# A change to a kernel

A Trainium2 kernel in raw Bass for eight cores. Each change is traced through the code before it is run; then its result is given, and at the end why.

## The inputs

From the reference program:

~~~python
D_MODEL = 1024
BATCH = 8
SEQ = 2048
DEPTH = 1
DEC_BATCH = 128
DEC_SEQ = 8
PAST_LEN = 8192
WINDOW = 128
A_HEADS = 8
A_KV_HEADS = 2
A_HEAD_DIM = 64
A_GROUP = A_HEADS // A_KV_HEADS
B_HEADS = 4
B_KEY_DIM = 128
B_VAL_DIM = 128
CONV_W = 4
DN_CHUNK = 64
CONV_DIM = B_HEADS * (2 * B_KEY_DIM + B_VAL_DIM)
D_FF = 2816
EPS = 1e-6
IN_SIZES = (A_HEADS * A_HEAD_DIM, A_KV_HEADS * A_HEAD_DIM, A_KV_HEADS * A_HEAD_DIM,
            CONV_DIM, B_HEADS * B_VAL_DIM, B_HEADS, B_HEADS, D_MODEL, D_MODEL)
IN_DIM = sum(IN_SIZES)
def setup_inputs(seed: int = 0) -> dict:
    key = jax.random.key(seed)
    ks = iter(jax.random.split(key, 32))
    def nrm(shape, scale=1.0):
        return scale * jax.random.normal(next(ks), shape, jnp.float32)
    def gain(n):
        return 1.0 + 0.02 * nrm((DEPTH, n))
    win_buf = min(WINDOW, PAST_LEN)
    dt = jnp.exp(jax.random.uniform(next(ks), (DEPTH, B_HEADS), jnp.float32, math.log(1e-3), math.log(1e-1)))
    return {
        'x_prompt': nrm((BATCH, SEQ, D_MODEL)),
        'x_sample': nrm((DEC_BATCH, DEC_SEQ, D_MODEL)),
        'cache_swa_k': nrm((DEPTH, DEC_BATCH, win_buf, A_KV_HEADS, A_HEAD_DIM)),
        'cache_swa_v': nrm((DEPTH, DEC_BATCH, win_buf, A_KV_HEADS, A_HEAD_DIM)),
        'state_conv': nrm((DEPTH, DEC_BATCH, CONV_W - 1, CONV_DIM)),
        'state_delta': nrm((DEPTH, DEC_BATCH, B_HEADS, B_KEY_DIM, B_VAL_DIM), 0.1),
        'ffn1_norm_pre': gain(D_MODEL),
        'ffn1_norm_post': gain(D_MODEL),
        'ffn1_w_up': nrm((DEPTH, D_MODEL, 2 * D_FF), D_MODEL ** -0.5),
        'ffn1_w_down': nrm((DEPTH, D_FF, D_MODEL), D_FF ** -0.5),
        'mix_norm_pre': gain(D_MODEL),
        'mix_norm_post': gain(D_MODEL),
        'w_in': nrm((DEPTH, D_MODEL, IN_DIM), D_MODEL ** -0.5),
        'attn_sinks': nrm((DEPTH, A_HEADS)),
        'conv_w': nrm((DEPTH, CONV_W, CONV_DIM), CONV_W ** -0.5),
        'dn_a_log': jnp.log(jax.random.uniform(next(ks), (DEPTH, B_HEADS), jnp.float32, 1.0, 16.0)),
        'dn_dt_bias': jnp.log(jnp.expm1(dt)),
        'dn_out_norm': gain(B_VAL_DIM),
        'w_branch_a': nrm((DEPTH, A_HEADS * A_HEAD_DIM, D_MODEL), (A_HEADS * A_HEAD_DIM) ** -0.5),
        'w_branch_b': nrm((DEPTH, B_HEADS * B_VAL_DIM, D_MODEL), (B_HEADS * B_VAL_DIM) ** -0.5),
        'w_out': nrm((DEPTH, D_MODEL, D_MODEL), D_MODEL ** -0.5),
        'ffn2_norm_pre': gain(D_MODEL),
        'ffn2_norm_post': gain(D_MODEL),
        'ffn2_w_up': nrm((DEPTH, D_MODEL, 2 * D_FF), D_MODEL ** -0.5),
        'ffn2_w_down': nrm((DEPTH, D_FF, D_MODEL), D_FF ** -0.5),
    }
~~~

## The kernel

This version passes the check below. Parts that the changes do not touch are left out, as marked.

~~~python
import numpy as np
import concourse.bass as bass
import concourse.mybir as mybir
from concourse.bass_utils import run_bass_kernel_spmd
F32 = mybir.dt.float32
BF16 = mybir.dt.bfloat16
AF = mybir.ActivationFunctionType
ALU = mybir.AluOpType
AX = mybir.AxisListType
D = 1024
DFF = 2816
NCORE = 8
EPS = 1e-6
NEG = -1e30
CF_NAMES = ['ident', 'ones', 'U_p', 'SL_p', 'U_s', 'SL_s']
CB_NAMES = ['ident', 'ones', 'negid', 'alpha', 'MB_p', 'm_prev', 'm_cur', 'm_prev0', 'm_cur0']
CS_NAMES = ['MB_s', 'BM', 'ms00', 'ms01', 'ms10', 'ms11', 'ms20', 'ms21', 'ms30', 'ms31']
CF = {n: i for i, n in enumerate(CF_NAMES)}
CB = {n: i for i, n in enumerate(CB_NAMES)}
CS = {n: i for i, n in enumerate(CS_NAMES)}
# ... lines 21 to 31 left out
    def by(self, *key):
        assert self.counted.get(key, self.value + self.step) == self.value + self.step, key
        self.value += self.step
        self.counted[key] = self.value
        return self.sem, self.step
    def at(self, *key):
        assert key in self.counted or not self.all_counted, (self.sem.name, key)
        return self.sem, self.counted.get(key, self.step)
# ... lines 40 to 45 left out
    def wait_ge(self, sem, value):
        if self.known.get(sem.name, 0) < value:
            self.known[sem.name] = value
            self.e.wait_ge(sem, value)
# ... lines 50 to 52 left out
        self.at = at
# ... lines 54 to 62 left out
def make_consts():
# ... lines 64 to 73 left out
    cf = np.stack([np.asarray(c[n], np.float32) for n in CF_NAMES], axis=1)
# ... lines 75 to 96 left out
    return [np.ascontiguousarray(a) for a in (cf, cb, cs)]
# ... lines 98 to 111 left out
def C(k, n):
    return k.cf[:, CF[n], :]
# ... lines 114 to 119 left out
def declare(nc, counted):
    k = Shared()
    k.nc, k.sig = nc, {}
# ... lines 123 to 127 left out
    k.cache_k, k.cache_v = din('cache_k', [16, 128, 128]), din('cache_v', [16, 128, 128])
    k.st_conv, k.st_delta = din('st_conv', [48, 1536]), din('st_delta', [16, 4, 128, 128])
    k.cf_d, k.cb_d = din('cf_in', [128, len(CF_NAMES), 128]), din('cb_in', [128, len(CB_NAMES), 128])
    k.cs_d = din('cs_in', [128, len(CS_NAMES), 128])
# ... lines 132 to 134 left out
    k.w_down = [din('w_down1', [128, 22, D]), din('w_down2', [128, 22, D])]
# ... lines 136 to 140 left out
    k.nk_s, k.nv_s = dout('nk_s', [16, 128, 128]), dout('nv_s', [16, 128, 128])
# ... lines 142 to 150 left out
    k.cf, k.cb = r.put('cf', [len(CF_NAMES), 128], F32), r.put('cb', [len(CB_NAMES), 128], BF16)
# ... lines 152 to 156 left out
    k.wup, k.wdn = r.put('wup', [22, 2, 8, 128], BF16), r.put('wdn', [22, D], BF16)
# ... lines 158 to 191 left out
    k.S, k.tmpS = r.put('S', [4, 128], F32), r.put('tmpS', [4, 128], F32)
# ... lines 193 to 212 left out
    k.nmax, k.rden, k.Obf = r.put('nmax', [8], F32), r.put('rden', [8], F32), r.put('Obf', [512], BF16)
    k.oast = r.put('oast', [2, 4, 128], BF16)
    k.obst = r.put('obst', [2, 4, 128], BF16)
    k.cvout, k.kvout = r.put('cvout', [1536], F32), r.put('kvout', [256], F32)
    last = r.at
    r = Region(nc, sam, W + 135168)
    k.cvd, k.qr, k.rdS = r.put('cvd', [16, 2, 128], BF16), r.put('qr', [4, 128], BF16), r.put('rdS', [512], F32)
    r = Region(nc, last, end)
    k.ck, k.kcT, k.vdup = r.put('ck', [16, 128], BF16), r.put('kcT', [16, 128], BF16), r.put('vdup', [2, 128], BF16)
    r = Region(nc, last, end)
    k.qz = r.put('qz', [16, 128], BF16)
    r = Region(nc, sam, W + 135168)
    k.scraw = r.put('scraw', [1536], F32)
    r = Region(nc, sam, W + 135168)
    k.Sst, k.Ssb = r.put('Sst', [16, 128], F32), r.put('Ssb', [16, 128], BF16)
    r = Region(nc, last, end)
    k.Zk, k.kdm = r.put('Zk', [16 * 136], BF16), r.put('kdm', [16, 128], BF16)
    r = Region(nc, W, pend)
    k.wgate, k.wbr = r.put('wgate', [16, 8, 128], BF16), r.put('wbr', [16, 4, 128], BF16)
    k.wo = r.put('wo', [8, D], BF16)
    r = Region(nc, W + 90112, W + 135168)
    k.hC = [r.put('hC%d' % i, [4, 8, 128], BF16) for i in range(2)]
    k.oaC = [r.put('oaC%d' % i, [4, 4, 128], BF16) for i in range(2)]
    k.obC = [r.put('obC%d' % i, [4, 4, 128], BF16) for i in range(2)]
    r = Region(nc, fence, end)
    k.mT = [r.put('mT%d' % i, [8, 512], BF16) for i in range(2)]
    k.sga = [r.put('sga%d' % i, [512], F32) for i in range(2)]
    k.sgb = [r.put('sgb%d' % i, [512], F32) for i in range(2)]
# ... lines 241 to 247 stand in the diff
        for i in range(2):
            sig('%s%d' % (name, i), 16)
    for j in range(11):
        sig('wup_in%d' % j, 16)
    for j in range(4):
        sig('wdn_in%d' % j, 16)
        sig('wfm_in%d' % j, 16)
        sig('wmrg_in%d' % j, 16)
    for name in (
            'small_exp', 'sq', 'root', 'sg', 'ssq2', 'pe_free', 'stc', 'silu', 'l2ln', 'rn', 'soft_a', 'd2s', 'eg', 'kdsc', 'nt',
            'pt', 'xs', 'sbf', 'osq', 'oln', 'orn', 'p_exp', 'ptA', 'oa', 'kct', 'sgate',
            'negA', 'sinks', 'recip', 'hb', 'hT', 'actT', 'r_sum', 'post', 'soft_v', 'spec', 'sct', 'conv_s', 'conv', 'kqv', 'nn',
            'qkd', 'kdec', 'pw', 'yw', 'vnew', 'tmps', 's_new', 'oz', 'nmax', 'ptD', 'rden', 'onorm', 'oaS', 'mm', 'state',
            'zero', 'x_add', 'hist_in', 'hist_out', 'sqb', 'ug', 'd2b', 'd2i', 'y0', 'qd', 'kde', 'sqq', 'ob', 'kz', 'vz', 'qz',
            'cvz', 'ssb', 'zk', 'kdm', 'mT',
            'tr', 'g_mm', 'u_mm', 'out_mm', 'dense', 'sct_tr', 'l2_mm', 'dec_mm', 'gq', 'dn_tr', 'lvl_mm', 'scan_mm', 'att_mm',
            'gate_mm'):
        sig(name)
    return k
def weave(*lists):
    out = [((i + 0.5) / len(x), n, v) for n, x in enumerate(lists) for i, v in enumerate(x)]
    return [v for _, _, v in sorted(out, key=lambda y: y[:2])]
def next_tiles(groups, gi, i):
    if gi + 1 >= len(groups):
        return []
    n, m = len(groups[gi]), len(groups[gi + 1])
    base = sum(len(g) for g in groups[:gi + 1])
# ... lines 275 to 277 left out
def proj_units(gi):
# ... lines 279 to 284 left out
    for i, t in enumerate(MIX_GROUPS[gi]):
# ... lines 286 to 291 left out
def mixer_plan():
    plan = proj_units(0)
    plan.insert(6, ('mtr',))
    sample = ['dec', 'ck', 'kkt', 'a0', 'ntr', 'b0', 'l1', 'c0', 'l2', 'a1', 'l3', 'b1', 'l4', 'c1', 'l5', 'l6', 'yl', 'ss0', 'ss1', 'ss2',
# ... lines 296 to 298 left out
    for gi in range(2, 5):
# ... lines 300 to 325 left out
    gi = 0 if d == 0 else 1 + (d - 1) // 4
# ... lines 327 to 336 left out
def pe_norm_transposes(q, k, w, places):
    S = k.sig
    for j, n in enumerate(places):
        q.wait_ge(*S['hb'].at(w, n))
        if j == 0 and n > 0:
            q.wait_ge(*S['hT'].at(w, n - 1))
        if j >= 2:
            q.wait_ge(*S['hT'].at(w, places[j - 2]))
        pe_transpose(q, k, w, n, j % 2, k.hb[:, n % 2, :])
def up_order(w, gi):
    return (list(range(16, 22)) + list(range(16))) if w == 2 and gi == 0 else list(range(22))
def pe_ffn(q, k, w):
    e, S = q.e, k.sig
    for gi, tiles in enumerate(FFN_GROUPS):
# ... lines 351 to 353 left out
        for i, j in enumerate(up_order(w, gi)):
# ... lines 355 to 367 left out
            x.then_inc(*S['g_mm'].by(w, gi, i))
# ... lines 369 to 375 left out
        for i in range(nt):
# ... lines 377 to 382 left out
            for hh in range(2):
                for j in range(22):
                    if gi == 0 and i == 0 and hh == 0 and j in (0, 6, 12, 17):
                        q.wait_ge(*S['wdn_in%d' % (0, 6, 12, 17).index(j)].at(w))
                    x = e.matmul(bank(k, b + hh), lhsT=k.actT[:, j, i * 128:(i + 1) * 128], rhs=k.wdn[:, j, hh * 512:(hh + 1) * 512],
                                 start=(j == 0), stop=(j == 21))
                x.then_inc(*S['out_mm'].by(w, n, hh))
            pe_norm_transposes(q, k, w, next_tiles(FFN_GROUPS, gi, i))
# ... lines 391 to 397 left out
    S = k.sig
# ... lines 399 to 404 left out
    e, S = q.e, k.sig
    kind, gi, u = p[0], p[1], p[-1]
# ... lines 407 to 440 left out
def pe_attention(q, k, d, step):
    e, S = q.e, k.sig
    gi, i, sl = where(d)
    g = int(step[1]) if step != 'od' else 0
    rows = slice(g * 64, (g + 1) * 64)
    if step[0] == 'a':
# ... lines 447 to 475 left out
        else:
            q.wait_ge(*S['qz'].at())
            q.wait_ge(*S['cs_in'].at())
# ... lines 479 to 528 left out
def pe_cache_keys(q, k):
    e, S = q.e, k.sig
    q.wait_ge(*S['ck_in'].at())
    for half in range(2):
        for b8 in range(8):
            x = e.transpose(out=bank16(k, 2 + half)[:, hcol(b8)], in_=k.ck[:, half * 8 + b8, :], identity=Cb(k, 'ident'))
        x.then_inc(*S['att_mm'].by('kc', half))
def pe_prep(q, k, d, step):
    e, S = q.e, k.sig
    gi, i, sl = where(d)
    sfx = '_s' if d == 0 else '_p'
    if step == 'dec':
# ... lines 541 to 546 left out
        if d == 0:
            q.wait_ge(*S['cs_in'].at())
# ... lines 549 to 595 left out
    e, S = q.e, k.sig
# ... lines 597 to 605 left out
    e, S = q.e, k.sig
    gi, i, sl = where(d)
# ... lines 608 to 641 left out
    e, S = q.e, k.sig
# ... lines 643 to 647 left out
    e, S = q.e, k.sig
# ... lines 649 to 653 left out
    q.wait_ge(*S['ssb'].at(h))
    q.wait_ge(*S['zk'].at(h))
    e.matmul(k.ps[:, 7, hcol(h)], lhsT=k.KQV[0][:, 0, h, 2, :], rhs=Cb(k, 'negid'), start=True, stop=False)
    for b in range(16):
        x = e.matmul(k.ps[:, 7, hcol(h)], lhsT=zk(k, b), rhs=k.Ssb[:, b, :], start=False, stop=(b == 15))
    x.then_inc(*S['scan_mm'].by('x', 0, h))
    q.wait_ge(*S['xs'].at(0, h))
    e.matmul(k.ps[:, 6, hcol(h)], lhsT=k.WT[:, h, :], rhs=k.Xs[:, h, :], start=True, stop=True).then_inc(*S['scan_mm'].by('v', 0, h))
    q.wait_ge(*S['qd'].at(0))
    for b in range(16):
        cols = slice(8 * b, 8 * b + 8)
        e.matmul(k.ps[:, 7, h * 128 + 8 * b:h * 128 + 8 * b + 8], lhsT=k.Ssb[:, b, :], rhs=k.qd[0][:, h, cols],
                 start=(b == 0), stop=False)
    q.wait_ge(*S['vnew'].at(0, h))
    x = e.matmul(k.ps[:, 7, hcol(h)], lhsT=k.vnew[:, h, :], rhs=k.QKd[0][:, h, :], start=False, stop=True)
    x.then_inc(*S['scan_mm'].by('o', 0, h))
    q.wait_ge(*S['kdm'].at(h))
    if h > 0:
        q.wait_ge(*S['state'].at(h - 1))
    for b in range(16):
        x = e.matmul(k.ps[:, 2 + b // 4, hcol(b % 4)], lhsT=k.kdm[:, b, :], rhs=k.vnew[:, h, :], start=True, stop=True)
    x.then_inc(*S['scan_mm'].by('k', 0, h))
def zk(k, b):
    return k.Zk[:, b * 128:(b + 1) * 128]
UNIT = {}
for _p in PLAN:
    if _p[0] in ('pk', 'pq', 'tm', 'conv', 'pz', 'l2', 'spec'):
        UNIT[_p[:-1]] = _p[-1]
# ... lines 682 to 687 stand in the diff
            ch = half * 6 + c6
            x = q.e.transpose(out=k.ps[:, 2 + half, c6 * 48:(c6 + 1) * 48], in_=k.scraw[0:48, hcol(ch)],
                              identity=C(k, 'ident')[0:48, 0:48])
        x.then_inc(*S['sct_tr'].by(half))
    for p in PLAN:
        if p[0] == 'mtr':
            q.wait_ge(*S['post'].at(0, 16))
            pe_mixer_transpose(q, k, 16, 6)
        elif p[0] == 'D':
            step, d = p[1], p[2]
            if step == 'ck':
                q.wait_ge(*S['sct'].at(1))
                pe_cache_keys(q, k)
            elif step in PREP:
                if d == 0 and step == 'dec':
                    q.wait_ge(*S['hT'].at('m', 16))
                pe_prep(q, k, d, step)
            elif step in ATT:
                if d == 0 and step == 'a0':
                    q.wait_ge(*S['kct'].at(1))
                pe_attention(q, k, d, step)
            elif step[:2] == 'ss':
                pe_scan_sample(q, k, int(step[2]))
            elif d == 0:
                if step == 'sn':
                    pe_scan_norm(q, k, 0)
            else:
                pe_scan(q, k, d, step)
        elif p[0] not in ('silu', 'soft'):
            pe_project(q, k, p)
def pe_merge(q, k):
    e, S = q.e, k.sig
    q.wait_ge(*S['oln'].at(16))
    hu = 0
    for gi, tiles in enumerate(MIX_GROUPS):
        nt, sl = len(tiles), gi % 2
        T = nt * 128
        q.wait_ge(*S['hC_in%d' % sl].at(gi))
        for c8 in range(8):
            if gi == 0:
                q.wait_ge(*S['wmrg_in%d' % (c8 // 2)].at(1))
            for half in range(2):
                b = (hu % 3) * 2
                if hu >= 3:
                    q.wait_ge(*S['mm'].at(hu - 3))
                for c in range(8):
                    x = e.matmul(bank(k, b, T), lhsT=k.wgate[:, 2 * c8 + half, c, :], rhs=k.hC[sl][:, 0:nt, c, :],
                                 start=(c == 0), stop=(c == 7))
                x.then_inc(*S['gate_mm'].by('g', hu))
                if c8 == 0:
                    q.wait_ge(*S['oC_in%d' % sl].at(gi, 1))
                src = k.oaC[sl] if half == 0 else k.obC[sl]
                for c in range(4):
                    x = e.matmul(bank(k, b + 1, T), lhsT=k.wbr[:, 2 * c8 + half, c, :], rhs=src[:, 0:nt, c, :],
                                 start=(c == 0), stop=(c == 3))
                x.then_inc(*S['gate_mm'].by('b', hu))
# ... lines 744 to 753 stand in the diff
    q.wait_ge(*S['wo_in'].at())
    q.wait_ge(*S['mT'].at(gi, 7))
    if gi < 4 or i < 2:
        if n > 0:
            q.wait_ge(*S['post'].at(1, n - 1) if gi < 4 or i == 0 else S['mm'].at(79))
    else:
        q.wait_ge(*S['post'].at(1, n - 2))
    for hh in range(2):
        for c in range(8):
            x = e.matmul(bank(k, b + hh), lhsT=k.mT[gi % 2][:, c, i * 128:(i + 1) * 128], rhs=k.wo[:, c, hh * 512:(hh + 1) * 512],
                         start=(c == 0), stop=(c == 7))
        x.then_inc(*S['out_mm'].by(1, n, hh))
def pe_program(e, k):
    q = Engine(e)
    S = k.sig
    q.wait_ge(*S['cb_in'].at())
    q.wait_ge(*S['const_in'].at('last'))
    pe_norm_transposes(q, k, 0, [0, 1, 2, 3])
    pe_ffn(q, k, 0)
    pe_mixer(q, k)
    pe_merge(q, k)
    pe_ffn(q, k, 2)
def act_norm(q, k, w, n):
    e, S = q.e, k.sig
    s = n % 2
    q.wait_ge(*S['Xn_in%d' % s].at(w, n))
    q.wait_ge(*S['sq'].so_far())
    e.activation(out=k.sqj[:, :], in_=k.Xn[:, s, :], func=AF.Square, accum_out=k.ssq[:, s:s + 1]).then_inc(*S['sq'].by(w, n))
    q.wait_ge(*S['sq'].at(w, n))
    if n >= 2:
        q.wait_ge(*S['hb'].at(w, n - 2))
    e.activation(out=k.rstd[:, s:s + 1], in_=k.ssq[:, s:s + 1], func=AF.Sqrt, bias=EPS, scale=1.0 / D).then_inc(*S['root'].by(w, n))
def act_mixer_norm(q, k, n):
    e, S = q.e, k.sig
# ... lines 788 to 796 left out
    e, S = q.e, k.sig
# ... lines 798 to 805 left out
def act_ffn(q, k, w):
    e, S = q.e, k.sig
    for gi, tiles in enumerate(FFN_GROUPS):
        n0, nt = first(FFN_GROUPS, gi), len(tiles)
        T = nt * 128
        for i in range(22):
            q.wait_ge(*S['g_mm'].at(w, gi, i))
# ... lines 813 to 819 left out
        for i in range(nt):
            for m in next_tiles(FFN_GROUPS, gi, i):
                act_norm(q, k, w, m)
# ... lines 823 to 826 left out
    e, S = q.e, k.sig
    kind, gi, u = p[0], p[1], p[-1]
# ... lines 829 to 877 left out
    e, S = q.e, k.sig
# ... lines 879 to 897 left out
    e, S = q.e, k.sig
# ... lines 899 to 908 left out
def act_step(q, k, step, d):
    e, S = q.e, k.sig
    gi, i, sl = where(d)
# ... lines 912 to 968 left out
        if d >= 2:
            q.wait_ge(*S['oa_out%d' % p].at(d - 2))
        e.copy(out=k.oast[:, p, :, :], in_=bank16(k, 2)[:, 0:512].rearrange("p (c n) -> p c n", n=128)).then_inc(*S['oa'].by(d))
    elif step == 'ck':
        for half in range(2):
            q.wait_ge(*S['att_mm'].at('kc', half))
            e.copy(out=k.kcT[:, half * 8:(half + 1) * 8, :],
                   in_=bank16(k, 2 + half).rearrange("p (b n) -> p b n", n=128)).then_inc(*S['kct'].by(half))
    elif step[:2] == 'ss':
        h = int(step[2])
        q.wait_ge(*S['scan_mm'].at('x', 0, h))
        e.copy(out=k.Xs[:, h, :], in_=k.ps[:, 7, hcol(h)]).then_inc(*S['xs'].by(0, h))
def act_merge(q, k):
    e, S = q.e, k.sig
    hu = 0
    for gi, tiles in enumerate(MIX_GROUPS):
        T = len(tiles) * 128
        for c8 in range(8):
            x = c8 % 2
            if c8 >= 2:
                q.wait_ge(*S['mT'].at(gi, c8 - 2))
            elif gi > 0:
                q.wait_ge(*S['mT'].at(gi - 1, 6 + c8))
            for half in range(2):
                q.wait_ge(*S['gate_mm'].at('g', hu))
                dst = k.sga[x] if half == 0 else k.sgb[x]
                e.activation(out=dst[:, 0:T], in_=bank(k, (hu % 3) * 2, T), func=AF.Sigmoid).then_inc(*S['sgate'].by(hu))
# ... lines 996 to 1008 stand in the diff
    q.wait_ge(*S['const_in'].at('last'))
    e.activation(out=k.negA[:, :], in_=k.smallp[:, 0:4], func=AF.Exp).then_inc(*S['small_exp'].by())
    for n in range(4):
        act_norm(q, k, 0, n)
    act_ffn(q, k, 0)
    for p in PLAN:
        if p[0] == 'mtr':
            act_mixer_norm(q, k, 16)
        elif p[0] == 'D':
            if p[1] == 'dec' and p[2] == 0:
                q.wait_ge(*S['zero'].at())
            act_step(q, k, p[1], p[2])
        elif p[0] == 'silu':
            act_silu(q, k, p[1], p[2])
        elif p[0] == 'soft':
            act_soft(q, k, p[1])
        else:
            act_project(q, k, p)
    act_merge(q, k)
    act_ffn(q, k, 2)
def dve_hb(q, k, w, n):
    e, S = q.e, k.sig
    s = n % 2
    q.wait_ge(*S['root'].at(w, n))
    e.reciprocal(out=k.rstd[:, s:s + 1], in_=k.rstd[:, s:s + 1]).then_inc(*S['recip'].by(w, n))
    q.wait_ge(*S['recip'].at(w, n))
    if n >= 2:
        q.wait_ge(*S['tr'].at(w, n - 2))
    e.tensor_scalar(out=k.hb[:, s, :], in0=k.Xn[:, s, :], scalar1=k.rstd[:, s:s + 1], scalar2=None,
                    op0=ALU.mult).then_inc(*S['hb'].by(w, n))
def dve_evict(q, k, w, n, place, bankno):
    e, S = q.e, k.sig
    q.wait_ge(*S['tr'].at(w, n))
    e.tensor_tensor(out=k.hT[:, :, place * 128:(place + 1) * 128], in0=bank16(k, bankno).rearrange("p (c n) -> p c n", n=128),
                    in1=bc(k.gpreT[:, w, :].unsqueeze(2), [128, 8, 128]), op=ALU.mult).then_inc(*S['hT'].by(w, n))
def dve_mixer_hb(q, k, n):
    e, S = q.e, k.sig
# ... lines 1046 to 1053 left out
    e, S = q.e, k.sig
# ... lines 1055 to 1060 left out
def dve_post(q, k, ph, n, b):
    e, S = q.e, k.sig
    q.wait_ge(*S['ssq2'].at(ph, n, 1))
    q.wait_ge(*S['post'].so_far())
    e.tensor_tensor(out=k.r1[:, :], in0=k.ss2[:, 0:1], in1=k.ss2[:, 1:2], op=ALU.add).then_inc(*S['r_sum'].by(ph, n))
    q.wait_ge(*S['root'].at('p', ph, n))
    e.reciprocal(out=k.r1[:, :], in_=k.r1[:, :]).then_inc(*S['recip'].by('p', ph, n))
    q.wait_ge(*S['recip'].at('p', ph, n))
    q.wait_ge(*S['gpost_in'].at(ph))
    if n > 0:
        q.wait_ge(*S['x_add'].at(ph, n - 1))
    for hh in range(2):
        x = e.scalar_tensor_tensor(out=k.tmp[:, hh * 512:(hh + 1) * 512], in0=bank(k, b + hh), scalar=k.r1[:, 0:1],
                                   in1=k.gpost[:, hh * 512:(hh + 1) * 512], op0=ALU.mult, op1=ALU.mult)
    x.then_inc(*S['post'].by(ph, n))
def dve_ffn(q, k, w):
    e, S = q.e, k.sig
    for gi, tiles in enumerate(FFN_GROUPS):
        n0, nt = first(FFN_GROUPS, gi), len(tiles)
        T = nt * 128
        for i, j in enumerate(up_order(w, gi)):
# ... lines 1082 to 1089 left out
        for i in range(nt):
# ... lines 1091 to 1093 left out
            for m in new[:2]:
                dve_hb(q, k, w, m)
            if w == 0 and i >= 1:
                dve_mixer_hb(q, k, n - 1)
            dve_post(q, k, w, n, 6 if i % 2 == 0 else 4)
            for x, m in enumerate(new):
                dve_evict(q, k, w, m, m - m0, x % 2)
                if x + 2 < len(new):
                    dve_hb(q, k, w, new[x + 2])
# ... lines 1103 to 1105 left out
CONV_NO = {c: i for i, c in enumerate(CONV_ORDER)}
def dve_conv(q, k, p):
    e, S = q.e, k.sig
    gi, ch, u = p[1], p[2], p[3]
# ... lines 1110 to 1129 left out
    e, S = q.e, k.sig
# ... lines 1131 to 1156 left out
def dve_spec(q, k, p):
    e, S = q.e, k.sig
    gi, i, m, u = p[1:]
    q.wait_ge(*S['dense'].at(u))
    if gi > 0:
        q.wait_ge(*S['small_out'].at('sample'))
# ... lines 1163 to 1168 left out
    e, S = q.e, k.sig
# ... lines 1170 to 1175 left out
def dve_step(q, k, step, d):
    e, S = q.e, k.sig
    gi, i, sl = where(d)
# ... lines 1179 to 1240 left out
    elif step[0] == 'c' and step != 'ck':
# ... lines 1242 to 1255 left out
    e, S = q.e, k.sig
# ... lines 1257 to 1263 left out
            q.wait_ge(*S['att_mm'].at('o', d - 1))
        e.tensor_tensor(out=k.Obf[:, g * 256:(g + 1) * 256].rearrange("p (c n) -> p c n", n=64), in0=O[:, :, 0:64],
                        in1=bc(k.rden[:, g * 4:(g + 1) * 4].unsqueeze(2), [128, 4, 64]), op=ALU.mult).then_inc(*S['onorm'].by(d, g))
        return
    if g == 1:
        q.wait_ge(*S['oaS'].at(0))
    e.reciprocal(out=k.rdS[:, :], in_=bank(k, 2)).then_inc(*S['rden'].by(d, g))
    q.wait_ge(*S['rden'].at(d, g))
    for c in range(4):
        h = g * 4 + c
        rows = slice((h % 2) * 64, (h % 2) * 64 + 64)
        x = e.tensor_tensor(out=k.oast[rows, 0, h // 2, :].rearrange("p (b t) -> p b t", t=8),
                            in0=k.ps[rows, 3, :].rearrange("p (b x t) -> p b x t", x=4, t=8)[:, :, c, :],
                            in1=k.rdS[rows, :].rearrange("p (b x t) -> p b x t", x=4, t=8)[:, :, c, :], op=ALU.mult)
    x.then_inc(*S['oaS'].by(g))
def dve_merge(q, k):
    e, S = q.e, k.sig
    hu = 0
    for gi, tiles in enumerate(MIX_GROUPS):
        T = len(tiles) * 128
        for c8 in range(8):
            x = c8 % 2
            for half in range(2):
                q.wait_ge(*S['gate_mm'].at('b', hu))
                q.wait_ge(*S['sgate'].at(hu))
                dst = k.sga[x] if half == 0 else k.sgb[x]
                e.tensor_tensor(out=dst[:, 0:T], in0=bank(k, (hu % 3) * 2 + 1, T), in1=dst[:, 0:T],
                                op=ALU.mult).then_inc(*S['mm'].by(hu))
# ... lines 1292 to 1306 stand in the diff
    q.wait_ge(*S['const_in'].at('last'))
    e.tensor_copy(out=k.shl[:, 0, :], in_=k.smallp[:, 8:16])
    e.tensor_copy(out=k.sks[:, 0, :], in_=k.smallp[:, 20:22]).then_inc(*S['sinks'].by('high'))
    q.wait_ge(*S['sinks'].at('high'))
    e.tensor_tensor(out=k.shl[:, 1, :], in0=k.smallp[:, 8:16], in1=k.shl[:, 0, :], op=ALU.subtract)
    e.tensor_tensor(out=k.sks[:, 1, :], in0=k.smallp[:, 20:22], in1=k.sks[:, 0, :], op=ALU.subtract).then_inc(*S['sinks'].by())
    q.wait_ge(*S['small_exp'].at())
    e.tensor_scalar(out=k.negA[:, :], in0=k.negA[:, :], scalar1=-1.0, scalar2=None, op0=ALU.mult).then_inc(*S['negA'].by())
    new = [0, 1, 2, 3]
    for m in new[:2]:
        dve_hb(q, k, 0, m)
    for m in new:
        dve_evict(q, k, 0, m, m, m % 2)
        if m + 2 < 4:
            dve_hb(q, k, 0, m + 2)
    dve_ffn(q, k, 0)
    for half in range(2):
        q.wait_ge(*S['sct_tr'].at(half))
        e.tensor_copy(out=k.scT[:, half * 6:(half + 1) * 6, :],
                      in_=k.ps[:, 2 + half, 0:288].rearrange("p (c n) -> p c n", n=48)).then_inc(*S['sct'].by(half))
    for p in PLAN:
        if p[0] == 'mtr':
            dve_mixer_hb(q, k, 16)
            dve_mixer_evict(q, k, 16, 6)
        elif p[0] == 'D':
            if p[1] == 'dec' and p[2] == 0:
                q.wait_ge(*S['zero'].at())
            dve_step(q, k, p[1], p[2])
        elif p[0] == 'conv':
            dve_conv(q, k, p)
        elif p[0] == 'soft':
            dve_soft(q, k, p[1])
        elif p[0] == 'l2':
            gi, h = p[1], p[2]
            nt = len(MIX_GROUPS[gi])
            q.wait_ge(*S['rn'].at(gi, h))
            if gi >= 2:
                q.wait_ge(*S['kde'].at(last_of(gi - 2)))
            e.tensor_tensor(out=k.KQV[gi % 2][:, 0:nt, h, 0, :], in0=k.acc[:, h, 0:nt * 128].rearrange("p (t n) -> p t n", n=128),
                            in1=k.rn[:, 0:nt * 128].rearrange("p (t n) -> p t n", n=128), op=ALU.mult).then_inc(*S['kqv'].by(gi, h))
        elif p[0] == 'spec':
            dve_spec(q, k, p)
    dve_merge(q, k)
    dve_ffn(q, k, 2)
def pool_add(q, k, ph, n):
    e, S = q.e, k.sig
    s = n % 2
    q.wait_ge(*S['Xr_in%d' % s].at(ph, n))
    q.wait_ge(*S['post'].at(ph, n))
    e.tensor_tensor(out=k.Xr[:, s, :], in0=k.Xr[:, s, :], in1=k.tmp[:, :], op=ALU.add).then_inc(*S['x_add'].by(ph, n))
# ... lines 1357 to 1365 stand in the diff
        q.wait_ge(*S['u_mm'].at(0, 4, (b1 * 2048 + 4095) // 4096 - 1))
        e.dma_start(out=k.wfm[:, b0:b1, :, :].rearrange("p b c n -> p b (c n)"), in_=k.w_fm[:, b0:b1, :]).then_inc(*S['wfm_in%d' % i].by())
    q.wait_ge(*S['u_mm'].at(0, 4, 11))
    e.dma_start(out=k.wtm[:, :, :], in_=k.w_tm[:, :, :]).then_inc(*S['wtm_in'].by())
def load_merge(q, k):
    e, S = q.e, k.sig
    q.wait_ge(*S['dense'].at(NDENSE - 1))
    q.wait_ge(*S['kqv'].at(4, 3))
    q.wait_ge(*S['conv'].at(4, 11))
    q.wait_ge(*S['silu'].at(4, 'z', 3))
    q.wait_ge(*S['spec'].at(NDENSE - 1))
    q.wait_ge(*S['hist_out'].so_far())
    for i in range(4):
        b = slice(4 * i, 4 * i + 4)
        e.dma_start(out=k.wgate[:, b, :, :].rearrange("p b c n -> p b (c n)"), in_=k.w_gate[:, b, :]).then_inc(*S['wmrg_in%d' % i].by(0))
        e.dma_start(out=k.wbr[:, b, :, :].rearrange("p b c n -> p b (c n)"), in_=k.w_br[:, b, :]).then_inc(*S['wmrg_in%d' % i].by(1))
    e.dma_start(out=k.wo[:, :, :], in_=k.w_o[:, :, :]).then_inc(*S['wo_in'].by())
def pool_mixer_start(q, k):
    e, S = q.e, k.sig
    q.wait_ge(*S['out_mm'].at(0, 16, 1))
    e.dma_start(out=k.cs[:, :, :], in_=k.cs_d[:, :, :]).then_inc(*S['cs_in'].by())
    for s in range(2):
        e.memset(k.Vb[s][:, :, :, 64:65], 1.0)
    e.memset(k.Vb[1][:, 0, :, 0:64], 0.0)
    e.memset(k.kT[1][:, 0:128], 0.0)
    e.memset(k.hist[:, :, :], 0.0).then_inc(*S['zero'].by('W'))
def pool_mixer_rest(q, k):
    e, S = q.e, k.sig
# ... lines 1394 to 1399 left out
    e.dma_start(out=k.ck[:, :, :], in_=k.cache_k.rearrange("b s d -> s b d")).then_inc(*S['ck_in'].by())
    q.wait_ge(*S['sct_tr'].at(1))
    for g in range(2):
        for x in range(2):
            e.dma_start(out=k.cvd[:, :, g, x * 64:(x + 1) * 64], in_=k.cache_v[:, :, g * 64:(g + 1) * 64].rearrange("b s d -> s b d")
                        ).then_inc(*S['cv_in'].by(2 * g + x))
def pool_project(q, k, p):
    e, S = q.e, k.sig
    kind, gi = p[0], p[1]
# ... lines 1409 to 1434 left out
def pool_step(q, k, step, d):
    e, S = q.e, k.sig
    gi, i, sl = where(d)
# ... lines 1438 to 1487 left out
    elif step == 'ck':
# ... lines 1489 to 1491 left out
def pool_sample_attention(q, k):
    e, S = q.e, k.sig
# ... lines 1494 to 1501 left out
    e.memset(k.kcT[:, :, 0:1], 0.0)
    e.memset(k.qz[:, :, :], 0.0).then_inc(*S['cvz'].by('qz'))
    q.wait_ge(*S['cvz'].at('qz'))
    qz = k.qz[:, :, :].rearrange("p (q b) n -> p q b n", b=4)
    for b in range(4):
        for c in range(4):
            x = e.tensor_copy(out=qz[:, :, b, 32 * b + 8 * c:32 * b + 8 * c + 8], in_=qs[:, c, :, b, :])
    x.then_inc(*S['qz'].by())
    q.wait_ge(*S['cv_in'].at(3))
    e.memset(k.cvd[0:1, :, :, :], 0.0).then_inc(*S['cvz'].by())
def pool_sample_scan(q, k, h):
    e, S = q.e, k.sig
    if h == 0:
        q.wait_ge(*S['oaS'].at(1))
        e.memset(k.Zk[:, :], 0.0).then_inc(*S['cvz'].by('zk'))
        q.wait_ge(*S['cvz'].at('zk'))
        q.wait_ge(*S['kdec'].at(0))
    else:
        q.wait_ge(*S['scan_mm'].at('k', 0, h - 1))
        q.wait_ge(*S['zk'].so_far())
    q.wait_ge(*S['state_in'].at(h))
    e.tensor_copy(out=k.Ssb[:, :, :], in_=k.Sst[:, :, :]).then_inc(*S['ssb'].by(h))
    e.tensor_copy(out=k.Zk[:, :].rearrange("p (b n) -> p b n", n=136)[:, :, 0:8],
                  in_=k.kde[0][:, h, :].rearrange("p (b t) -> p b t", t=8)).then_inc(*S['zk'].by(h))
    e.tensor_tensor(out=k.kdm[:, :, :], in0=bc(k.kdec[0][:, h, :].unsqueeze(1), [128, 16, 128]),
                    in1=bc(Cs(k, 'BM')[:, 0:16].unsqueeze(2), [128, 16, 128]), op=ALU.mult).then_inc(*S['kdm'].by(h))
def pool_merge(q, k):
# ... lines 1529 to 1534 stand in the diff
        T = len(tiles) * 128
        for c8 in range(8):
            hu = (gi * 8 + c8) * 2
            q.wait_ge(*S['mm'].at(hu + 1))
            e.tensor_tensor(out=k.mT[gi % 2][:, c8, 0:T], in0=k.sga[c8 % 2][:, 0:T], in1=k.sgb[c8 % 2][:, 0:T],
# ... lines 1540 to 1567 stand in the diff
            if p[1] == 'dec' and p[2] == 14:
                load_merge(q, k)
            if p[1] == 'dec' and p[2] == 0:
                pool_mixer_rest(q, k)
            pool_step(q, k, p[1], p[2])
        elif p[0] in ('conv', 'l2'):
            pool_project(q, k, p)
    pool_merge(q, k)
    for n in range(17):
        pool_add(q, k, 2, n)
def sp_load(q, k, ph, n):
    e, S = q.e, k.sig
    s = n % 2
    if n >= 2:
        q.wait_ge(*S['x_out%d' % s].at(ph, n - 2))
        if ph == 0:
            q.wait_ge(*S['hb'].at('m', n - 2))
    elif ph == 1:
        pass
    elif ph == 2:
        q.wait_ge(*S['x_out%d' % s].at(1, 16 - s))
    t = MIX_SEQ[n] if ph == 1 else FFN_SEQ[n]
    if ph == 0:
        src = k.x_s if t == 16 else k.x_p[t * 128:(t + 1) * 128, :]
    else:
        src = k.x1_d[t] if ph == 1 else k.x2_d[t]
    e.dma_start(out=k.Xr[:, s, :], in_=src).then_inc(*S['Xr_in%d' % s].by(ph, n))
def sp_store(q, k, ph, n):
    e, S = q.e, k.sig
# ... lines 1597 to 1601 left out
    else:
        dst = k.x1_d[t] if ph == 0 else k.x2_d[t]
    e.dma_start(out=dst, in_=k.Xr[:, s, :]).then_inc(*S['x_out%d' % s].by(ph, n))
    if ph == 0:
        q.wait_ge(*S['hT'].at('m', n))
        e.dma_start(out=k.h1_d[t], in_=k.hTm[:, s, :]).then_inc(*S['h1_out%d' % s].by(n))
def sp_norm_load(q, k, w, n):
    e, S = q.e, k.sig
    t = FFN_SEQ[n]
    if n >= 2:
        q.wait_ge(*S['hb'].at(w, n - 2))
    if w == 0:
        src = k.x_s if t == 16 else k.x_p[t * 128:(t + 1) * 128, :]
    else:
        m = MIX_SEQ.index(t)
        q.wait_ge(*S['x_out%d' % (m % 2)].at(1, m))
        src = k.x2_d[t]
    e.dma_start(out=k.Xn[:, n % 2, :], in_=src).then_inc(*S['Xn_in%d' % (n % 2)].by(w, n))
def sp_ffn(q, k, w):
    slots = [(gi, i) for gi, tiles in enumerate(FFN_GROUPS) for i in range(len(tiles))]
    for m in next_tiles(FFN_GROUPS, 0, 0):
        sp_norm_load(q, k, w, m)
    for n, (gi, i) in enumerate(slots):
        sp_load(q, k, w, n)
        for m in next_tiles(FFN_GROUPS, gi, i)[2:]:
            sp_norm_load(q, k, w, m)
        if n + 1 < len(slots):
            for m in next_tiles(FFN_GROUPS, *slots[n + 1])[:2]:
# ... lines 1630 to 1637 stand in the diff
    if gi == 0:
        q.wait_ge(*S['u_mm'].at(0, 4, 21))
    else:
        q.wait_ge(*S['dense'].at(max(u for p, u in UNIT.items() if p[1] == gi - 1)))
    for t in tiles:
        n = FFN_SEQ.index(t)
        q.wait_ge(*S['h1_out%d' % (n % 2)].at(n))
    e.dma_start(out=k.hB[:, 0:len(tiles), :, :].rearrange("p t c n -> p t (c n)"),
                in_=k.h1_d[tiles[0]:tiles[0] + len(tiles)].rearrange("t p x -> p t x")).then_inc(*S['hB_in'].by(gi))
def sp_specials(q, k, gi, i):
    e, S = q.e, k.sig
    out = S['small_out']
    q.wait_ge(*S['spec'].at(UNIT[('spec', gi, i, 3)]))
    if gi == 0:
        for b in range(16):
            e.dma_start(out=k.nk_s[b, 120:128, :], in_=k.kvout[8 * b:8 * b + 8, 0:128]).then_inc(*out.by('nk', b))
            e.dma_start(out=k.nv_s[b, 120:128, :], in_=k.kvout[8 * b:8 * b + 8, 128:256]).then_inc(*out.by('nv', b))
            e.dma_start(out=k.ncv_s[b, :, :], in_=k.cvout[8 * b + 5:8 * b + 8, :]).then_inc(*out.by(*(('ncv', b) if b < 15 else ('sample',))))
    else:
        e.dma_start(out=k.nk_p[:, :], in_=k.kvout[:, 0:128]).then_inc(*out.by('nkp'))
        e.dma_start(out=k.nv_p[:, :], in_=k.kvout[:, 128:256]).then_inc(*out.by('nvp'))
        e.dma_start(out=k.ncv_p[:, :], in_=k.cvout[125:128, :]).then_inc(*out.by('prompt'))
def sp_mixer(q, k):
    e, S = q.e, k.sig
    q.wait_ge(*S['out_mm'].at(0, 16, 1))
    e.dma_start(out=k.scraw[0:48, :], in_=k.st_conv[:, :]).then_inc(*S['scraw_in'].by())
    sp_group_load(q, k, 0)
    sp_store(q, k, 0, 16)
    sp_group_load(q, k, 1)
    for p in PLAN:
# ... lines 1668 to 1671 left out
        elif p[0] == 'D' and p[1] in ('ss0', 'ss1', 'ss2', 'ss3'):
# ... lines 1673 to 1675 left out
            else:
                q.wait_ge(*S['state_out'].at(h - 1))
            e.dma_start(out=k.Sst[:, :, :], in_=k.st_delta[:, h].rearrange("b d e -> d b e")).then_inc(*S['state_in'].by(h))
            q.wait_ge(*S['state'].at(h))
            e.dma_start(out=k.nd_s[:, h].rearrange("b d e -> d b e"), in_=k.Sst[:, :, :]).then_inc(*S['state_out'].by(h))
# ... lines 1681 to 1688 left out
    e.dma_start(out=k.nd_p.rearrange("h d e -> d h e"), in_=k.S[:, :, :]).then_inc(*S['nd_out'].by())
def sp_merge_load(q, k, gi):
    e, S = q.e, k.sig
    tiles, sl = MIX_GROUPS[gi], gi % 2
    ts = slice(tiles[0], tiles[0] + len(tiles))
    if gi >= 2:
        q.wait_ge(*S['gate_mm'].at('b', 16 * (gi - 1) - 1))
    e.dma_start(out=k.hC[sl][:, 0:len(tiles), :, :].rearrange("p t c n -> p t (c n)"),
                in_=k.h1_d[ts].rearrange("t p x -> p t x")).then_inc(*S['hC_in%d' % sl].by(gi))
    e.dma_start(out=k.oaC[sl][:, 0:len(tiles), :, :].rearrange("p t c n -> p t (c n)"),
                in_=k.oa_d[ts].rearrange("t p x -> p t x")).then_inc(*S['oC_in%d' % sl].by(gi, 0))
    e.dma_start(out=k.obC[sl][:, 0:len(tiles), :, :].rearrange("p t c n -> p t (c n)"),
                in_=k.ob_d[ts].rearrange("t p x -> p t x")).then_inc(*S['oC_in%d' % sl].by(gi, 1))
def sp_gpost(q, k, ph):
    q.e.dma_start(out=k.gpost[:, :], in_=k.gpost_d[:, ph, :]).then_inc(*k.sig['gpost_in'].by(ph))
def sp_merge(q, k):
    S = k.sig
    q.wait_ge(*S['oln'].at(16))
    q.wait_ge(*S['oz'].at(16))
    q.wait_ge(*S['sqq'].at(16))
    for s in range(2):
        q.wait_ge(*S['oa_out%d' % s].at(16 - s))
        q.wait_ge(*S['ob_out%d' % s].at(16 - s))
    sp_merge_load(q, k, 0)
    sp_merge_load(q, k, 1)
    q.wait_ge(*S['nd_out'].at())
    sp_gpost(q, k, 1)
    for gi in range(1, 6):
        for i in range(len(MIX_GROUPS[gi - 1])):
            n = first(MIX_GROUPS, gi - 1) + i
            sp_load(q, k, 1, n)
            if n > 0:
                sp_store(q, k, 1, n - 1)
            if gi == 5 and i == 0:
                sp_norm_load(q, k, 2, 2)
                sp_norm_load(q, k, 2, 3)
        if gi + 1 <= 4:
            sp_merge_load(q, k, gi + 1)
        if gi == 4:
            for n in range(2):
                sp_norm_load(q, k, 2, n)
    sp_store(q, k, 1, 16)
    q.wait_ge(*S['post'].at(1, 16))
    sp_gpost(q, k, 2)
# ... lines 1733 to 1749 stand in the diff
    sp_ffn(q, k, 2)
    for s in range(2):
        q.wait_ge(*S['x_out%d' % s].at(2, 16 - s))
    q.wait_ge(*S['nd_out'].at())
    q.wait_ge(*S['small_out'].at('prompt'))
    q.wait_ge(*S['state_out'].at(3))
def build(counted):
    nc = bass.Bass("TRN2", target_bir_lowering=False)
    k = declare(nc, counted)
    with nc.Block() as block:
        @block.tensor
        def _(e):
            pe_program(e, k)
        @block.scalar
        def _(e):
            act_program(e, k)
        @block.vector
        def _(e):
            dve_program(e, k)
        @block.gpsimd
        def _(e):
            pool_program(e, k)
        @block.sync
        def _(e):
            sp_program(e, k)
    return nc
def build_nc():
# ... lines 1777 to 1779 left out
def prep_inputs(inp):
# ... lines 1781 to 1810 left out
    shared = {
        'cf_in': carr, 'cb_in': cbarr, 'cs_in': csarr, 'gpost': gpost, 'gpreT': gpreT, 'smallp': smallp, 'convw': convw,
# ... lines 1813 to 1817 left out
    for c in range(NCORE):
# ... lines 1819 to 1821 left out
        m['cache_k'] = f(np.asarray(inp['cache_swa_k'])[0, 16 * c:16 * c + 16].reshape(16, 128, 128))
        m['cache_v'] = f(np.asarray(inp['cache_swa_v'])[0, 16 * c:16 * c + 16].reshape(16, 128, 128))
# ... lines 1824 to 1828 left out
def kernel(**inputs):
# ... lines 1830 to 1842 left out
    nk_s = g('nk_s').reshape(1, 128, 128, 2, 64)
    nv_s = g('nv_s').reshape(1, 128, 128, 2, 64)
    ncv_s = g('ncv_s').reshape(1, 128, 3, 1536)
    nd_s = g('nd_s').reshape(1, 128, 4, 128, 128)
    return (y_p, y_s, nk_p, nv_p, ncv_p, nd_p, nk_s, nv_s, ncv_s, nd_s)
~~~

## The check

Each version is built for the chip and then run in the instruction-level simulator with its race detector on. The run must end, and the outputs must be finite and agree with the reference within bounds. A version can fail by a data race, a semaphore race, a deadlock, NaN or inf, wrong values, a read of memory that it has not written, or a refusal by the build. The simulator fills memory that was never written with NaN and refuses most reads of bytes that still belong to an earlier tile. The race detector takes semaphore waits and drains, with what follows from them, as order. Queue order serves between TensorE's matmuls and transposes, except in the row-tile case below; on another engine it does not order a compute instruction's write after an earlier compute instruction's read, whatever the distance. It also counts as data races, when nothing orders them, two engines on one PSUM bank and 32-partition quadrant, reads included; two matmuls from different row tiles of one tiling mode into one bank and quadrant; and two Pool instructions in which different Q7 cores both read or both write the same 16 partitions, the cores being counted from each operand's start partition. A wait on an engine's compute instruction covers its earlier compute instructions. Most reads of SBUF or PSUM bytes last written under another tensor's name are refused, padding included.

## Change 1, to the kernel above

~~~diff
--- before.py
+++ after.py
@@ -241,7 +241,7 @@
     k.ps = nc.alloc_psum_tensor("ps", [128, 8, 512], F32)
     def sig(name, step=1):
         k.sig[name] = Signal(nc, name, counted, step)
-    for name in ('const_in', 'cb_in', 'gpost_in', 'scraw_in', 'cs_in', 'ck_in', 'cv_in', 'state_in', 'state_out', 'nd_out',
+    for name in ('const_in', 'cf_in', 'cb_in', 'gpost_in', 'scraw_in', 'cs_in', 'ck_in', 'cv_in', 'state_in', 'state_out', 'nd_out',
                  'small_out', 'hB_in', 'wo_in', 'wtm_in'):
         sig(name, 16)
     for name in ('Xn_in', 'Xr_in', 'x_out', 'h1_out', 'oa_out', 'ob_out', 'hC_in', 'oC_in'):
@@ -682,6 +682,7 @@
 def pe_mixer(q, k):
     S = k.sig
     q.wait_ge(*S['scraw_in'].at())
+    q.wait_ge(*S['cf_in'].at())
     q.wait_ge(*S['hT'].at('m', 15))
     for half in range(2):
         for c6 in range(6):
@@ -744,10 +745,12 @@
                 hu += 1
             if gi > 0 and c8 % 2 == 1 and c8 // 2 < len(MIX_GROUPS[gi - 1]):
                 pe_output(q, k, gi - 1, c8 // 2, 6)
-    for i in range(4):
+    q.wait_ge(*S['mm'].at(77))
+    pe_norm_transposes(q, k, 2, [0, 1])
+    pe_output(q, k, 4, 0, 6)
+    pe_norm_transposes(q, k, 2, [2, 3])
+    for i in range(1, 4):
         pe_output(q, k, 4, i, 6 if i % 2 == 0 else 4)
-        if i % 2 == 1:
-            pe_norm_transposes(q, k, 2, [i - 1, i])
 def pe_output(q, k, gi, i, b):
     e, S = q.e, k.sig
     n = first(MIX_GROUPS, gi) + i
@@ -996,13 +999,12 @@
                 hu += 1
             if gi > 0 and c8 % 2 == 1 and c8 // 2 < len(MIX_GROUPS[gi - 1]):
                 act_post(q, k, 1, first(MIX_GROUPS, gi - 1) + c8 // 2, 6)
-    act_norm(q, k, 2, 0)
-    act_norm(q, k, 2, 1)
+            if gi == 4 and c8 in (4, 6):
+                act_norm(q, k, 2, c8 // 2 - 2)
+    act_norm(q, k, 2, 2)
+    act_norm(q, k, 2, 3)
     for i in range(4):
         act_post(q, k, 1, first(MIX_GROUPS, 4) + i, 6 if i % 2 == 0 else 4)
-        if i % 2 == 1 and i == 1:
-            act_norm(q, k, 2, 2)
-            act_norm(q, k, 2, 3)
 def act_program(e, k):
     q = Engine(e)
     S = k.sig
@@ -1292,15 +1294,16 @@
                 hu += 1
             if gi > 0 and c8 % 2 == 1 and c8 // 2 < len(MIX_GROUPS[gi - 1]):
                 dve_post(q, k, 1, first(MIX_GROUPS, gi - 1) + c8 // 2, 6)
-    dve_hb(q, k, 2, 0)
-    dve_hb(q, k, 2, 1)
-    for i in range(4):
+            if gi == 4 and c8 in (5, 7):
+                dve_hb(q, k, 2, (c8 - 5) // 2)
+    for m in range(2):
+        dve_evict(q, k, 2, m, m, m)
+        dve_hb(q, k, 2, m + 2)
+    dve_post(q, k, 1, 13, 6)
+    for m in range(2, 4):
+        dve_evict(q, k, 2, m, m, m % 2)
+    for i in range(1, 4):
         dve_post(q, k, 1, first(MIX_GROUPS, 4) + i, 6 if i % 2 == 0 else 4)
-        if i % 2 == 1:
-            for m in (i - 1, i):
-                dve_evict(q, k, 2, m, m, m % 2)
-                if m + 2 < 4:
-                    dve_hb(q, k, 2, m + 2)
 def dve_program(e, k):
     q = Engine(e)
     S = k.sig
@@ -1357,9 +1360,9 @@
 def load_up(q, k, w, pair):
     q.e.dma_start(out=k.wup[:, 2 * pair:2 * pair + 2, :, :, :].rearrange("p j g c n -> p j (g c n)"),
                   in_=k.w_up[w // 2][:, 2 * pair:2 * pair + 2, :]).then_inc(*k.sig['wup_in%d' % pair].by(w))
-def load_down(q, k, w):
-    for i, (j0, j1) in enumerate([(0, 6), (6, 12), (12, 17), (17, 22)]):
-        q.e.dma_start(out=k.wdn[:, j0:j1, :], in_=k.w_down[w // 2][:, j0:j1, :]).then_inc(*k.sig['wdn_in%d' % i].by(w))
+def load_down(q, k, w, part):
+    j0, j1 = ((0, 6), (6, 12), (12, 17), (17, 22))[part]
+    q.e.dma_start(out=k.wdn[:, j0:j1, :], in_=k.w_down[w // 2][:, j0:j1, :]).then_inc(*k.sig['wdn_in%d' % part].by(w))
 def load_projections(q, k):
     e, S = q.e, k.sig
     for i, (b0, b1) in enumerate([(0, 5), (5, 9), (9, 17), (17, 21)]):
@@ -1529,6 +1532,8 @@
     e, S = q.e, k.sig
     q.wait_ge(*S['oln'].at(16))
     q.wait_ge(*S['oz'].at(16))
+    q.wait_ge(*S['oC_in0'].at(0, 1))
+    q.wait_ge(*S['oC_in1'].at(1, 1))
     for pair in range(8, 11):
         load_up(q, k, 2, pair)
     for gi, tiles in enumerate(MIX_GROUPS):
@@ -1540,28 +1545,40 @@
                             op=ALU.add).then_inc(*S['mT'].by(gi, c8))
             if gi == 4 and c8 % 2 == 1:
                 load_up(q, k, 2, c8 // 2)
+            if gi == 4 and c8 == 4:
+                load_up(q, k, 2, 4)
             if gi > 0 and c8 % 2 == 1 and c8 // 2 < len(MIX_GROUPS[gi - 1]):
                 pool_add(q, k, 1, first(MIX_GROUPS, gi - 1) + c8 // 2)
-    load_up(q, k, 2, 4)
+    pool_add(q, k, 1, 13)
     load_up(q, k, 2, 5)
-    load_down(q, k, 2)
-    for n in range(13, 16):
-        pool_add(q, k, 1, n)
+    pool_add(q, k, 1, 14)
+    load_down(q, k, 2, 0)
+    pool_add(q, k, 1, 15)
     q.wait_ge(*S['out_mm'].at(1, 16, 1))
     load_up(q, k, 2, 6)
+    pool_add(q, k, 1, 16)
     load_up(q, k, 2, 7)
-    pool_add(q, k, 1, 16)
+    for part in range(1, 4):
+        load_down(q, k, 2, part)
 def pool_program(e, k):
     q = Engine(e)
     S = k.sig
     e.dma_start(out=k.cb[:, :, :], in_=k.cb_d[:, :, :]).then_inc(*S['cb_in'].by())
-    for pair in range(11):
+    for n in range(2):
+        q.wait_ge(*S['Xn_in%d' % n].at(0, n))
+    load_up(q, k, 0, 0)
+    load_up(q, k, 0, 1)
+    for n in range(2, 4):
+        q.wait_ge(*S['Xn_in%d' % (n % 2)].at(0, n))
+    for pair in range(2, 11):
         load_up(q, k, 0, pair)
-    load_down(q, k, 0)
+    for part in range(4):
+        load_down(q, k, 0, part)
     for n in range(17):
         if n == 13:
             load_projections(q, k)
         pool_add(q, k, 0, n)
+    q.wait_ge(*S['cf_in'].at())
     pool_mixer_start(q, k)
     for p in PLAN:
         if p[0] == 'D':
@@ -1630,8 +1647,14 @@
                 sp_norm_load(q, k, w, m)
         if n > 0:
             sp_store(q, k, w, n - 1)
+        if w == 0 and n == 6:
+            sp_caches(q, k)
     if w == 2:
         sp_store(q, k, w, 16)
+def sp_caches(q, k):
+    e, S = q.e, k.sig
+    e.dma_start(out=k.nk_s[:, 0:120, :], in_=k.cache_k[:, 8:128, :]).then_inc(*S['small_out'].by('ck'))
+    e.dma_start(out=k.nv_s[:, 0:120, :], in_=k.cache_v[:, 8:128, :]).then_inc(*S['small_out'].by('cv'))
 def sp_group_load(q, k, gi):
     e, S = q.e, k.sig
     tiles = MIX_GROUPS[gi]
@@ -1733,17 +1756,16 @@
 def sp_program(e, k):
     q = Engine(e)
     S = k.sig
-    e.dma_start(out=k.cf[:, :, :], in_=k.cf_d[:, :, :]).then_inc(*S['const_in'].by('cf'))
+    sp_norm_load(q, k, 0, 0)
+    sp_norm_load(q, k, 0, 1)
     e.dma_start(out=k.gpreT[:, :, :], in_=k.gpreT_d[:, :, :]).then_inc(*S['const_in'].by('gpreT'))
     e.dma_start(out=k.smallp[:, :], in_=k.smallp_d[:, :]).then_inc(*S['const_in'].by('smallp'))
     e.dma_start(out=k.convw[:, :, :], in_=k.convw_d[:, :, :]).then_inc(*S['const_in'].by('last'))
-    sp_norm_load(q, k, 0, 0)
-    sp_norm_load(q, k, 0, 1)
-    sp_gpost(q, k, 0)
     sp_norm_load(q, k, 0, 2)
     sp_norm_load(q, k, 0, 3)
-    e.dma_start(out=k.nk_s[:, 0:120, :], in_=k.cache_k[:, 8:128, :]).then_inc(*S['small_out'].by('ck'))
-    e.dma_start(out=k.nv_s[:, 0:120, :], in_=k.cache_v[:, 8:128, :]).then_inc(*S['small_out'].by('cv'))
+    e.dma_start(out=k.cf[:, :, :], in_=k.cf_d[:, :, :]).then_inc(*S['cf_in'].by())
+    q.wait_ge(*S['g_mm'].at(0, 0, 4))
+    sp_gpost(q, k, 0)
     sp_ffn(q, k, 0)
     sp_mixer(q, k)
     sp_merge(q, k)
~~~

### Trace

1. The diff, in order.
 - `declare`: new DMA signal `cf_in`, step 16.
 - `pe_mixer`: wait on `cf_in` before the `scraw` transposes.
 - `pe_merge` tail: a wait on `mm` 77, transposes [0, 1], output 13 (banks 6, 7), transposes [2, 3], outputs 14 to 16.
 - `act_merge`: `act_norm(2, 0)` and `(2, 1)` move into group 4 at c8 = 4 and 6; norms 2 and 3 follow the loop.
 - `dve_merge`: `dve_hb` 0 and 1 at c8 = 5 and 7; evictions and `hb` 2, 3 interleaved with post 13.
 - `load_down`: one part per call.
 - `pool_merge`: waits on `oC_in0` and `oC_in1`, earlier pair 4, new order of adds and loads.
 - `pool_program`: waits on `Xn_in`, parts of `load_down`, wait on `cf_in`.
 - `sp_ffn`/`sp_caches`: the two cache copies move to slot 6 of FFN 1.
 - `sp_program`: norm loads first, `cf` later on its own signal, `gpost` after `g_mm` (0, 0, 4).

2. Constants. `const_in` now counts gpreT 16, smallp 32, last 48. The waits printed ask for `at('last')`, the full count of 48, so no partial count is trusted. For `cf`, PE waits in `pe_mixer` before `C(k, 'ident')`. DVE waits `sct_tr` after that, and Pool waits `cf_in` before the `memset` that signals `zero`, which ACT and DVE wait for before step `dec` of d = 0. Uses of `cf` in ACT's left-out projection lines cannot be checked here.

3. Start of SP and Pool. SP issues `Xn` 0 and 1, the constants, then `Xn` 2, whose `sp_norm_load` waits `hb` (0, 0). That needs `act_norm(0, 0)`, PE's `cb_in` and no later SP work. DVE's `hb` needs only `root` and the constants, and these are already issued. Pool waits `Xn_in` 0 and 1, then loads pairs 0 and 1, then waits `Xn_in` 2 and 3, all of which SP issues without Pool. SP's `g_mm` (0, 0, 4) needs wup pairs 0 to 2, which Pool issues after `Xn` 3. No cycle. `gpost` arrives late, but `dve_post` waits `gpost_in` of its phase, and down parts 0 to 3 still go out in the same order.

4. Cache copies. `k.nk_s[:, 0:120, :]` and rows 120 to 128 in `sp_specials` are disjoint in DRAM. `small_out` is counted cumulatively in issue order; `ck` and `cv` still precede the `nk` copies, so the totals at `sample` and `prompt` are unchanged.

5. PSUM banks in the merge tail. Units use banks `(hu % 3) * 2` and the next one. There are 5 × 16 = 80 units: hu 77 is on 4, 5; hu 78 on 0, 1; hu 79 on 2, 3. Transposes [0, 1] write bank 0 and bank 1. Is bank 0 free of ACT's sigmoid for hu 78? PE waits `mm` 77, which covers sgate 77 and not 78. `hb` (2, 0) follows `mm` 75 on DVE (c8 = 5), and its `root` is issued by ACT before unit 74. In the printed lines neither orders sgate 78 before the transpose into bank 0. Bank 1 is closed: `hb` (2, 1) is after c8 = 7, hence after `mm` 79. So bank 0 is a possible conflict, since the Trainium skill's PSUM page makes two engines on one bank and quadrant a collision. The body of `pe_transpose` is left out, so a wait inside it is not visible.

6. Transposes [2, 3] wait for `hT` (2, 1), because j = 0 and n = 2. DVE runs evict 0, hb 2, evict 1, hb 3, post 13. Evict 1 needs only transpose 1, and `hb` 2 needs `tr` (2, 0). Output 13 on banks 6, 7 waits `post` (1, 12), which DVE does in the loop at c8 = 7. No cycle inside this stretch.

7. The new place of `act_norm(2, 0)`: ACT runs it in group 4 right after the c8 = 4 units. It starts with `q.wait_ge(*S['Xn_in%d' % s].at(w, n))`, that is `Xn_in0` for (2, 0). When does SP issue that load? In `sp_merge`, `if gi == 4: for n in range(2): sp_norm_load(q, k, 2, n)` stands after the inner loop over `MIX_GROUPS[3]`.

 The numbers: `dve_post(q, k, 1, 13, 6)` makes group 4 begin at 13, and group 3 is 9 to 12. SP's inner trips at gi = 4 are load 9, store 8; load 10, store 9; load 11, store 10; load 12, store 11. Only then come norm loads 0 and 1.

8. Is store 11 able to go before ACT passes c8 = 4? `sp_store(1, 11)` stores `Xr` after tile 11 has been added; its wait line is in the left-out part. Even without reading it, a second line gives a bound: load 12 is `sp_load(q, k, 1, 12)`, which waits `x_out0` (1, 10), so store 10 must finish, which involves tile 10.
 - Tile 10 is added by Pool at group 4, c8 = 3: `first(MIX_GROUPS, 3) + 1` = 10. ACT's `act_post` for it is at c8 = 3, before the norm. That part closes.
 - Tile 11 is added at c8 = 5 (9 + 5 // 2 = 11). `pool_add` waits `post` (1, 11); `dve_post` waits `ssq2` (1, 11, 1); `act_post(q, k, 1, 11, 6)` is called in ACT's trip c8 = 5, two sigmoid units after the blocked norm.

 The store must hold the sum `k.Xr + k.tmp`, since it is the value written to `k.x2_d[t]` that FFN 2 reads; the passing kernel gives right values free of a race, so the store is ordered after `x_add` (1, 11).

9. The cycle, then:
 - ACT at c8 = 4 waits `Xn_in0` (2, 0).
 - SP has to get past store 11, which waits `x_add` (1, 11) on Pool.
 - Pool waits `post` (1, 11) on DVE, and also `mm` 75.
 - DVE waits `ssq2` (1, 11, 1), and before it sgate 74 and 75.
 - Those are ACT instructions of c8 = 5, queued behind the norm.

 The PSUM page states that ScalarE queues are strict FIFO, so ACT cannot go round the wait. Does another path load `Xn` for (2, 0)? `sp_ffn` calls `next_tiles(FFN_GROUPS, 0, 0)`, tiles of the next group, and only after `sp_merge`. `Xn_in0` (2, 0) counts above all the FFN 1 loads, so an old count does not satisfy it. Before the change ACT called `act_norm(2, 0)` after the whole loop, when `act_post` 11 and 12 were done; that is the order the hunk takes away. The diff does not touch `sp_merge`.

10. Remaining places. Pool's waits on `oC_in0` (0, 1) and `oC_in1` (1, 1) hang on SP's first two merge loads, which need no Pool merge work. Pair 4 and pair 2 at c8 = 4 and 5 would come after the stall. In the tail, pool adds 13 to 16 follow posts in order, and `out_mm` (1, 16, 1) needs output 16, which waits `post` (1, 14); Pool has added 14 and 15 by then. None of this is reached.

11. Weighing. The bank 0 overlap with sgate 78 is open, but it lies after c8 = 7 of group 4. The circle through ACT, SP, Pool and DVE closes at c8 = 4, on every schedule, since it rests on queue order alone. The forecast is that the run stops there with the engines waiting on each other.

Verdict before the run: it deadlocks (chance of passing: 3 in 100).

### Result

The version deadlocked.

~~~text
DeadlockException: Deadlock detected!
simulate(): machine quiescent with 5 timeline(s) still parked — deadlock:
  Core 0: DVE waits for ACT, ACT waits for SP, SP waits for PL, PL waits for DVE.
  Core 0: DVE is stuck at I-18348 (EventSemaphore, just before kernel.py:1292): sgate (Sem179) is 74 and must be >= 75. ACT I-14924 (Activation, kernel.py:998) would add 1, but comes 6 instructions after I-14918, where ACT is stuck; 5 more instructions would add to it.
  Core 0: ACT is stuck at I-14918 (EventSemaphore, just before kernel.py:784): Xn_in0 (Sem115) is 144 and must be >= 160. SP I-20515 (DMACopy, kernel.py:1636) would add 16, but comes 2 instructions after I-20513, where SP is stuck; 8 more instructions would add to it.
  Core 0: SP is stuck at I-20513 (EventSemaphore, just before kernel.py:1621): x_add (Sem211) is 28 and must be >= 29. PL I-20047 (TensorTensor, kernel.py:1359) would add 1, but comes 5 instructions after I-20042, where PL is stuck; 22 more instructions would add to it.
  Core 0: PL is stuck at I-20042 (EventSemaphore, just before kernel.py:1544): mm (Sem208) is 74 and must be >= 76. DVE I-18349 (TensorTensor, kernel.py:1292) would add 1, but comes 1 instruction after I-18348, where DVE is stuck; 5 more instructions would add to it.
  Core 0: PE is stuck at I-9501 (EventSemaphore, just before kernel.py:735): mm (Sem208) is 74 and must be >= 75. DVE I-18349 (TensorTensor, kernel.py:1292) would add 1, but comes 1 instruction after I-18348, where DVE is stuck; 5 more instructions would add to it.
~~~

## Trying a fix

Step 9 found this circle: DVE at sgate 74 of 75, ACT at Xn_in0 144 of 160, SP at x_add 28 of 29, Pool at mm 74 of 76. The norms must follow `act_post` 11. Step 5's open bank 0 overlap needs `mm` 78, not 77.

~~~diff
--- before.py
+++ after.py
@@ -746,5 +746,5 @@
             if gi > 0 and c8 % 2 == 1 and c8 // 2 < len(MIX_GROUPS[gi - 1]):
                 pe_output(q, k, gi - 1, c8 // 2, 6)
-    q.wait_ge(*S['mm'].at(77))
+    q.wait_ge(*S['mm'].at(78))
     pe_norm_transposes(q, k, 2, [0, 1])
     pe_output(q, k, 4, 0, 6)
@@ -1000,5 +1000,5 @@
             if gi > 0 and c8 % 2 == 1 and c8 // 2 < len(MIX_GROUPS[gi - 1]):
                 act_post(q, k, 1, first(MIX_GROUPS, gi - 1) + c8 // 2, 6)
-            if gi == 4 and c8 in (4, 6):
+            if gi == 4 and c8 in (5, 7):
                 act_norm(q, k, 2, c8 // 2 - 2)
     act_norm(q, k, 2, 2)
~~~

At c8 = 5 ACT now issues `act_post` 11 first, so post 11, add 11 and store 11 complete and SP reaches both norm loads. DVE asks for the same norms at c8 = 5 and 7, after its posts. The wait for `mm` 78 also covers sgate 78, closing banks 0 and 1. The index `c8 // 2 - 2` still gives 0 and 1. The left-out buffer placements and the earlier `hb` writes remain a risk. Chance of passing: 87 in 100.

The patched version passed the check.

The run confirms that the ring is gone. The patch cures it; the patched version was not run on a chip. "The norms must follow `act_post` 11" is too strong: norm (2, 1) at c8 = 6 already followed it, and SP could issue the load for (2, 0) ahead of store 11. Each norm gives up one c8 trip of its early place. No run tested the wait for `mm` 78 alone.

## Why change 1 failed

The deciding rule is queue order: an instruction queued behind a wait cannot help to satisfy it. It comes from the code's order on ACT and SP, with the strict FIFO of ScalarE's queue from the Trainium skill's PSUM page. Before the change, ACT called norm (2, 0) after the whole loop, behind `act_post` 11 and 12. A chip would hang too (not run), since the waits can never be met.

The trace in hindsight. Steps 7 to 9 decide it and hold. Step 8 inferred the left-out wait of `sp_store` from the stored sum; the message confirms it as `x_add`.

Step 3 says of `hb` (0, 0): "That needs `act_norm(0, 0)`, PE's `cb_in`". `dve_hb` waits for PE only through `tr`, and only for n >= 2, so `hb` (0, 0) does not need `cb_in`.

Step 3 also says "SP's `g_mm` (0, 0, 4) needs wup pairs 0 to 2, which Pool issues after `Xn` 3". Pairs 0 and 1 are issued after `Xn_in` of 0 and 1; only pair 2 follows `Xn` 3. The conclusion of no cycle there stands.

Step 10 says "Pair 4 and pair 2 at c8 = 4 and 5 would come after the stall". That holds for pair 2 only: Pool stands at the `mm` wait of c8 = 5, so it has already issued pair 4. "None of this is reached" is likewise too wide: Pool has also passed the waits on `oC_in0` and `oC_in1`.

The bank 0 doubt of step 5 is not settled by a run: the failing version stopped before those transposes, and the patched version waits for `mm` 78, which covers sgate 78.

To carry over. When a wait is moved earlier on an in-order queue, find where the awaited instruction is issued and check that nothing before it on its own queue depends, directly or through other engines, on work queued behind the wait.
